# A change to a kernel

A Trainium2 kernel in raw Bass for eight cores. Each change is traced through the code before it is run; then its result is given, and at the end why.

## The inputs

From the reference program:

~~~python
D_MODEL = 2048
BATCH = 8
SEQ = 2048
DEPTH = 1
N_META = 16
D_RNN = D_MODEL
N_RNN_BLOCKS = 8
RNN_BLOCK = D_RNN // N_RNN_BLOCKS
CONV_WIDTH = 4
LRU_C = 8.0
LRU_MIN_RAD = 0.9
LRU_MAX_RAD = 0.999
HEAD_DIM = 64
N_Q_HEADS = D_MODEL // HEAD_DIM
N_KV_HEADS = N_Q_HEADS // 8
GROUP = N_Q_HEADS // N_KV_HEADS
D_ATTN = N_Q_HEADS * HEAD_DIM
D_KV = N_KV_HEADS * HEAD_DIM
WINDOW = 128
BLOCK = 128
ROPE_THETA = 10000.0
NEG_INF = -1e30
N_BRANCHES = 2
LN_EPS = 1e-5
DEEPNORM_ALPHA = (2.0 * DEPTH) ** 0.25
DEEPNORM_BETA = (8.0 * DEPTH) ** -0.25
OFF_GR = D_RNN
OFF_Q = 2 * D_RNN
OFF_K = OFF_Q + D_ATTN
OFF_V = OFF_K + D_KV
OFF_GA = OFF_V + D_KV
OFF_G = OFF_GA + D_ATTN
D_IN = OFF_G + N_BRANCHES * D_MODEL
kernel_name = "hybrid_rglru_swa_sink_gated_merge"
def setup_inputs(seed: int = 0) -> dict:
    key = jax.random.key(seed)
    ks = jax.random.split(key, 24)
    f32 = jnp.float32
    nrm = lambda k, shape, scale: jax.random.normal(k, shape, f32) * scale
    u = jax.random.uniform(ks[12], (DEPTH, D_RNN), f32, LRU_MIN_RAD, LRU_MAX_RAD)
    s_rad = u ** (1.0 / LRU_C)
    lru_lambda = jnp.log(s_rad) - jnp.log1p(-s_rad)
    return {
        "x": jax.random.normal(ks[0], (BATCH, SEQ, D_MODEL), f32),
        "meta_tokens": nrm(ks[1], (N_META, D_MODEL), 1.0),
        "ln_emb_g": 1.0 + nrm(ks[2], (D_MODEL,), 0.01),
        "ln_emb_b": nrm(ks[3], (D_MODEL,), 0.01),
        "w_in": nrm(ks[4], (DEPTH, D_MODEL, D_IN), D_MODEL ** -0.5),
        "b_in": nrm(ks[5], (DEPTH, D_IN), 0.01),
        "conv_w": nrm(ks[6], (DEPTH, CONV_WIDTH, D_RNN), CONV_WIDTH ** -0.5),
        "conv_b": nrm(ks[7], (DEPTH, D_RNN), 0.01),
        "w_ra": nrm(ks[8], (DEPTH, N_RNN_BLOCKS, RNN_BLOCK, RNN_BLOCK), RNN_BLOCK ** -0.5),
        "b_ra": nrm(ks[9], (DEPTH, D_RNN), 0.01),
        "w_ri": nrm(ks[10], (DEPTH, N_RNN_BLOCKS, RNN_BLOCK, RNN_BLOCK), RNN_BLOCK ** -0.5),
        "b_ri": nrm(ks[11], (DEPTH, D_RNN), 0.01),
        "lru_lambda": lru_lambda,
        "sinks": nrm(ks[13], (DEPTH, N_Q_HEADS), 0.5),
        "w_rnn_out": nrm(ks[14], (DEPTH, D_RNN, D_MODEL), D_RNN ** -0.5 * DEEPNORM_BETA),
        "w_attn_out": nrm(ks[15], (DEPTH, D_ATTN, D_MODEL), D_ATTN ** -0.5 * DEEPNORM_BETA),
        "w_o": nrm(ks[16], (DEPTH, D_MODEL, D_MODEL), D_MODEL ** -0.5 * DEEPNORM_BETA),
        "b_o": nrm(ks[17], (DEPTH, D_MODEL), 0.01),
        "ln_g": 1.0 + nrm(ks[18], (DEPTH, D_MODEL), 0.01),
        "ln_b": nrm(ks[19], (DEPTH, D_MODEL), 0.01),
    }
~~~

## The kernel

This version passes the check below. Parts that the changes do not touch are left out, as marked.

~~~python
import contextlib
import numpy as np
import ml_dtypes
import concourse.bass as bass
import concourse.mybir as mybir
from concourse.bass_utils import run_bass_kernel_spmd
F32 = mybir.dt.float32
BF16 = mybir.dt.bfloat16
AF = mybir.ActivationFunctionType
ALU = mybir.AluOpType
D = 2048
SEQ = 2048
NMETA = 16
NT = 1024
OFF_GR, OFF_Q, OFF_K, OFF_V, OFF_GA, OFF_G = 2048, 4096, 6144, 6400, 6656, 8704
D_IN = 12800
LN_EPS = 1e-5
# ... lines 18 to 23 stand in the diff
CHUNKS_M = [((0, 348), (348, 346), (694, 346)), ((0, 512), (512, 512))]
OFFS = (NMETA, 0)
class Signal:
    def __init__(self, sem, counts):
        self.sem = sem
        self.counts = counts
        self.n = 0
    def step(self, key, by=1):
        self.n += by
        self.counts[key] = self.n
        return by
# ... lines 35 to 40 left out
    def wait_ge(self, signal, key):
        v = signal.at(key)
        if v > self.upto.get(id(signal), 0):
            self.upto[id(signal)] = v
            self.e.wait_ge(signal.sem, v)
class Plan:
    def __init__(self):
        self.steps = []
        self.bank = {}
# ... lines 50 to 53 left out
        self.zpool = [0, 1, 2]
        self.zc = self.sc = self.wc = self.mc = 0
        self.in_slot = [None] * RING
        for ps in range(2):
            self.one(ps)
    def add(self, *step):
        self.steps.append(step)
    def z(self, key, tile=None):
        self.zc += 1
        self.bank[key] = self.zpool[self.zc % len(self.zpool)]
# ... lines 64 to 66 left out
    def s(self, key):
        self.sc += 1
        self.bank[key] = 3 + self.sc % 3
# ... lines 70 to 83 left out
    def rope(self, *key):
        self.number("rope", key)
# ... lines 86 to 102 stand in the diff
            while pace[0] >= 1.0:
                pace[0] -= 1.0
# ... lines 105 to 119 left out
                pump()
            self.rope(ps, "k", c)
# ... lines 122 to 149 stand in the diff
            for k in waiting[1]:
                self.add("silu3", k)
            waiting[1] = waiting[0]
# ... lines 153 to 250 left out
        self.zpool = [0, 1, 2]
        if ps == 0:
# ... lines 253 to 262 left out
            for bi in range(9):
# ... lines 264 to 290 left out
                    q_tiles(0, 0)
                    q_chunk(0, 0, 0)
# ... lines 293 to 298 stand in the diff
            self.add("carry", 0)
# ... lines 300 to 305 stand in the diff
            k_chunk(0)
            k_chunk(1)
            for p in range(2):
                q_tiles(0, p)
# ... lines 310 to 317 stand in the diff
            q_chunk(kh + 1, 0, 0)
            q_chunk(kh + 1, 0, 1)
            ga_tile(4 * kh + 4)
# ... lines 321 to 348 left out
        self.zpool = [0, 1, 2, 6, 7]
# ... lines 350 to 368 left out
        self.zpool = [0, 1, 2, 3, 4, 5]
# ... lines 370 to 378 left out
        self.zpool = [0, 1, 2, 3, 4, 5, 6, 7]
# ... lines 380 to 382 left out
        for tb in range(3):
# ... lines 384 to 388 left out
        for tb in range(3):
            out(tb, 0)
            out(tb, 1)
        for tb in range(3):
# ... lines 393 to 397 left out
        for tb in range(3, 8):
# ... lines 399 to 402 left out
    plan = Plan()
# ... lines 404 to 406 left out
def emit(plan, counts):
    nc = bass.Bass("TRN2", target_bir_lowering=False)
    def din(name, shape, dt=F32):
        return nc.dram_tensor(name, list(shape), dt, kind="ExternalInput").ap()
# ... lines 411 to 420 left out
    ge_d = din("ge_bc", [128, D])
    be_d = din("be_bc", [128, D])
    bo_d = din("bo_bc", [128, D])
    lg_d = din("lg_bc", [128, D])
# ... lines 425 to 432 stand in the diff
    sbuf = nc.alloc_sbuf_tensor_at("s_all", [128, (END - BASE) // 4], F32, offset=BASE)[:]
    def sb(shape, dt, off):
        n = int(np.prod(shape)) * (2 if dt == BF16 else 4)
        assert BASE <= off and off + n <= END and off % 32 == 0, (off, n)
        w0, cnt = (off - BASE) // 4, int(np.prod(shape))
        v = sbuf[:, w0:w0 + (n + 3) // 4]
        if dt == BF16:
            v = v.bitcast(BF16)
        v = v[:, 0:cnt]
        if len(shape) == 2:
            v = v.rearrange("p (a b) -> p a b", a=shape[0])
        elif len(shape) == 3:
            v = v.rearrange("p (a b c) -> p a b c", a=shape[0], b=shape[1])
        return v
    top = [BASE]
    def bump(shape, dt):
        n = int(np.prod(shape)) * (2 if dt == BF16 else 4)
        t = sb(shape, dt, top[0])
# ... lines 451 to 467 stand in the diff
    rs_all = bump([17], F32)
    stats = [bump([4, 6], F32) for i in range(2)]
# ... lines 470 to 479 stand in the diff
    wg = [bump([2, 2, 256], BF16) for i in range(2)]
    stg = sb([16, 128], BF16, top[0] - 4096)
    HT0 = top[0]
    OG0 = HT0 + 33280
    AT0 = OG0 + 32768
    MX0 = AT0 + 32768
    F0 = MX0 + 32768
    FE = F0 + (END - F0) // 32 * 32
    regs = [HT0, OG0]
    HT = [sb([16, NMETA + NT], BF16, HT0), sb([16, NT], BF16, OG0)]
    OG = [sb([16, NT], BF16, OG0), sb([16, NT], BF16, HT0)]
    AT = sb([16, NT], BF16, AT0)
    MX = sb([16, NT], BF16, MX0)
    xb = [sb([D], F32, AT0 + 8192 * i) for i in range(4)]
    xn = [sb([D], F32, OG0 + 8192 * i) for i in range(3)]
    Qg = [sb([4, NT], BF16, MX0), sb([4, NT], BF16, MX0 + 24576)]
# ... lines 496 to 510 stand in the diff
    xc = sb([2, WX], F32, MX0 + 8352)
    xcb = sb([2, WX], BF16, MX0 + 16672)
    s1b = [sb([512], F32, MX0 + 20832 + 2048 * i) for i in range(2)]
    tr = [sb([WX], F32, MX0 + 24928), sb([WX], F32, F0)]
# ... lines 515 to 517 left out
    G2, B2 = sb([D], F32, F0), sb([D], F32, F0 + 8192)
    xj = [sb([D], F32, F0 + 16384 + 8192 * i) for i in range(2)]
    hj = sb([D], BF16, F0 + 32768)
    wo01 = sb([2, 16, 512], BF16, F0)
# ... lines 522 to 528 stand in the diff
        pe_z = signal("pe_dense_done")
        pe_t = signal("pe_turned")
        pe_s = signal("pe_scores_done")
        pe_o = signal("pe_heads_done")
# ... lines 533 to 535 left out
        act_p = signal("act_probabilities")
# ... lines 537 to 540 left out
        act_const = signal("act_const")
        act_stg = signal("act_stage_full")
        dve_init = signal("dve_init")
# ... lines 544 to 546 left out
        dve_v = signal("dve_v_written")
        dve_rope = signal("dve_rope")
        dve_mask = signal("dve_masked")
        dve_head = signal("dve_heads_out")
        dve_silu = signal("dve_silu")
        dve_carry = signal("dve_carry")
# ... lines 553 to 559 left out
        dve_o = signal("dve_output")
        held = signal("pool_held")
        x_in = [signal(f"x_in{i}") for i in range(4)]
        c_in = {n: signal("in_" + n) for n in ("cln", "sink", "cst", "cstb", "cos0", "sin0", "cos1", "sin1", "wvf", "gain", "bias", "shift")}
# ... lines 564 to 572 left out
        y_out = [signal(f"y_out{i}") for i in range(3)]
        y_part = [signal(f"y_part{i}") for i in range(4)]
        def move_of(key):
            return moved[plan.nth["move", key] % MOVES]
# ... lines 577 to 581 left out
        def wide_v(ps):
            return wv_f if ps == 0 else wv2[plan.slot[1, "v"] // 2]
# ... lines 584 to 590 left out
        def tensor_program(e):
            w = Once(e)
            freed = {}
            def h_ready(ps, c1, kc):
                if ps == 0:
                    bi = max(0, (c1 - NMETA + 127) // 128)
                    w.wait_ge(dve_h, (bi, 0))
                    w.wait_ge(act_h, (bi, 3))
                elif kc % 4 == 0:
                    w.wait_ge(h_in[kc // 4], 0)
            def take(b):
                for signal_, key in freed.get(b, ()):
                    w.wait_ge(signal_, key)
            def dense(key, tile):
# ... lines 605 to 621 left out
                elif kind == "y":
                    which, c, h = key[2:]
                    wt, src = wz[plan.slot[tile]], (AT, OG[ps])[which]
# ... lines 625 to 631 left out
                    for kc in range(16):
                        mm = e.matmul(bank, lhsT=wt[:, kc, :], rhs=src[:, kc, 512 * h:512 * h + 512], start=kc == 0, stop=kc == 15)
                    mm.then_inc(pe_z.sem, pe_z.step(key))
# ... lines 635 to 646 stand in the diff
                    wait_weights(w, tile)
# ... lines 648 to 654 stand in the diff
                    tb, cg = key[2:]
                    wo = wo01[:, cg] if cg < 2 else wo23[ps][:, cg - 2]
                    w.wait_ge(dve_y, (ps, "mx", 15, 1))
                    take(b)
                    for kc in range(16):
                        if kc % 4 == 0:
                            w.wait_ge(wo_in[kc // 4], (ps, cg, kc // 4))
                        mm = e.matmul(bank, lhsT=MX[:, kc, tb * 128:tb * 128 + 128], rhs=wo[:, kc, :], start=kc == 0, stop=kc == 15)
                    mm.then_inc(pe_z.sem, pe_z.step(key))
                    freed[b] = [(dve_o, key)]
            for kind, *rest in plan.steps:
# ... lines 666 to 668 left out
                elif kind == "turn":
# ... lines 670 to 672 left out
                    w.wait_ge(c_in["cln"], 0)
                    w.wait_ge(dve_norm, (bi, 2))
                    take(b)
                    for j in range(4):
                        kc = 4 * g + j
                        mm = e.transpose(out=BK[b][:, j * 128:j * 128 + n], in_=xn[bi % 3][0:n, kc * 128:kc * 128 + 128], identity=identf[0:n, 0:n])
# ... lines 679 to 735 stand in the diff
                elif kind == "gate":
                    ps, _, ft, gi, c = key
                    nb, f2 = ft // 2, ft % 2
                    cs, n = CHUNKS_M[ps][c]
# ... lines 740 to 743 left out
                    for kc in range(2):
                        mm = e.matmul(BK[b][:, 0:n], lhsT=wg[nb % 2][:, gi, kc, f2 * 128:f2 * 128 + 128], rhs=xcb[:, kc, cs:cs + n], start=kc == 0, stop=kc == 1)
# ... lines 746 to 756 left out
        def scalar_program(e):
# ... lines 758 to 763 left out
            for kind, *rest in plan.steps:
# ... lines 765 to 771 left out
                elif kind == "leave" and key[1] > 0:
# ... lines 773 to 775 left out
                    for j in range(4):
                        kc = 4 * g + j
                        a = e.activation(out=HT[0][:, kc, col0:col0 + n], in_=BK[plan.bank[0, "t", bi, g]][:, j * 128:j * 128 + n], func=AF.Identity,
                                         scale=ge_c[:, kc:kc + 1], bias=be_c[:, kc:kc + 1])
                    a.then_inc(act_h.sem, act_h.step((bi, g)))
                elif kind == "consts":
# ... lines 782 to 813 stand in the diff
                    w.wait_ge(pe_o, (ps, kh, n, 1))
                    if n >= 2 or kh > 0:
                        w.wait_ge(dve_head, (ps, kh, n - 2, 1) if n >= 2 else (ps, kh - 1, n + 6, 1))
                    e.activation(out=lt, in_=BK[7], func=AF.Ln).then_inc(act_r.sem, act_r.step((ps, kh, n, 0)))
                    w.wait_ge(act_r, (ps, kh, n, 0))
                    e.activation(out=lt, in_=lt, func=AF.Exp, scale=-1.0).then_inc(act_r.sem, act_r.step((ps, kh, n, 1)))
                elif kind == "silu2":
                    i = plan.nth["ga", key] % 2
                    w.wait_ge(dve_silu, key + (1,))
                    e.activation(out=gs[i], in_=gz[i], func=AF.Exp, scale=-1.0).then_inc(act_silu.sem, act_silu.step(key + (0,)))
# ... lines 824 to 826 left out
                    e.activation(out=gs[i], in_=gs[i], func=AF.Exp, scale=-1.0).then_inc(act_silu.sem, act_silu.step(key + (2,)))
                elif kind == "xr":
                    ps, _, ft, c = key
                    cs, n = CHUNKS_M[ps][c]
                    w.wait_ge(pe_z, key)
# ... lines 832 to 838 stand in the diff
                    ps, _, ft, gi, c = key
                    f2 = ft % 2
                    cs, n = CHUNKS_M[ps][c]
                    table("exp_and_others")
                    w.wait_ge(dve_carry, "halves")
# ... lines 844 to 914 left out
        def vector_program(e):
            w = Once(e)
            def block_stats(x, n, st_, mv, sig, key):
                for j in range(4):
                    e.bn_stats(out=st_[0:n, j, :], in_=x[0:n, j * 512:(j + 1) * 512]).then_inc(sig.sem, sig.step((key, j)))
                w.wait_ge(sig, (key, 3))
                e.bn_aggr(out=mv, in_=st_[0:n].rearrange("p a b -> p (a b)")).then_inc(sig.sem, sig.step((key, 4)))
            def v4(a):
                return a.rearrange("p (a b) -> p a b", a=4)
            for kind, *rest in plan.steps:
                key = rest[0]
# ... lines 926 to 933 stand in the diff
                    if key >= 2:
# ... lines 935 to 955 left out
                elif kind == "meta_h":
                    w.wait_ge(dve_h, (0, 0))
# ... lines 958 to 976 stand in the diff
                    cs, n = (CHUNKS_M if key[1] == "k" else CHUNKS)[ps][c]
                    t = TK if key[1] == "k" else TQ + 4 * key[2] + 2 * key[3]
                    bA, bB = bin_c[:, t:t + 1], bin_c[:, t + 1:t + 2]
# ... lines 980 to 983 left out
                    t1, t2, t3, t4 = [r[:, 0:n] for r in rt]
                    w.wait_ge(c_in["cst"], 0)
# ... lines 986 to 991 left out
                    e.scalar_tensor_tensor(out=t4, in0=zA, scalar=bA, in1=sin, op0=ALU.add, op1=ALU.mult).then_inc(dve_rope.sem, dve_rope.step(key + (1,)))
                    w.wait_ge(pe_z, key + (1,))
                    e.scalar_tensor_tensor(out=t2, in0=zB, scalar=bB, in1=sin, op0=ALU.add, op1=ALU.mult).then_inc(dve_rope.sem, dve_rope.step(key + (2,)))
                    e.scalar_tensor_tensor(out=t3, in0=zB, scalar=bB, in1=cos, op0=ALU.add, op1=ALU.mult).then_inc(dve_rope.sem, dve_rope.step(key + (3,)))
# ... lines 996 to 998 left out
                    e.tensor_tensor(out=d[:, 0, 0:n], in0=t1, in1=t2, op=ALU.subtract).then_inc(dve_rope.sem, dve_rope.step(key + (4,)))
                    w.wait_ge(dve_rope, key + (3,))
# ... lines 1001 to 1025 stand in the diff
                    dst = OG[ps][:, 4 * kh:4 * kh + 4, n * 128:n * 128 + 128]
                    w.wait_ge(pe_o, key + (0,))
                    w.wait_ge(act_r, key + (1,))
                    if kh == 0:
                        e.tensor_tensor(out=dst, in0=v4(BK[6]), in1=v4(lt), op=ALU.mult).then_inc(dve_head.sem, dve_head.step(key + (1,)))
# ... lines 1031 to 1045 left out
                elif kind == "silu3":
# ... lines 1047 to 1050 left out
                    if j < 4:
# ... lines 1052 to 1054 left out
                        e.tensor_tensor(out=dst, in0=gs[i], in1=dst, op=ALU.mult).then_inc(dve_silu.sem, dve_silu.step(key + (4,)))
                    else:
                        e.tensor_tensor(out=dst, in0=gz[i], in1=gs[i], op=ALU.mult).then_inc(dve_silu.sem, dve_silu.step(key + (3,)))
                    dve_silu.counts[plan.nth["ga", key]] = dve_silu.n
                elif kind == "halo":
                    ps, ft = key
# ... lines 1061 to 1067 stand in the diff
                    e.tensor_copy(out=xr[:, ft % 2, 0:3], in_=halo[:, ft, :]).then_inc(dve_conv.sem, dve_conv.step((ps, ft, "in")))
                elif kind == "conv":
# ... lines 1070 to 1084 left out
                    e.tensor_copy(out=halo[:, ft, :], in_=xr[:, f2, W:W + 3]).then_inc(dve_conv.sem, dve_conv.step((ps, ft, "halo")))
# ... lines 1086 to 1103 left out
                        e.memset(a2[:, :, 0:1], 1.0).then_inc(dve_u.sem, dve_u.step((ps, "first", nb)))
# ... lines 1105 to 1145 left out
                            dve_y.sem, dve_y.step((ps, "mx", c, h)))
# ... lines 1147 to 1260 left out
        def sync_program(e):
            w = Once(e)
            def load_x(bi):
                src, n = x_block(bi)[:2]
                e.dma_start(out=xb[bi % 4][0:n, :], in_=src).then_inc(x_in[bi % 4].sem, x_in[bi % 4].step(bi, 16))
            def load(name, key, dst, src):
                e.dma_start(out=dst, in_=src).then_inc(c_in[name].sem, c_in[name].step(key, 16))
            for kind, *rest in plan.steps:
                key = rest[0]
                if kind == "start":
# ... lines 1271 to 1277 stand in the diff
                    load("cstb", 0, cstb[:], cb_d)
                elif kind == "normal" and key + 4 < 9:
# ... lines 1280 to 1285 left out
                elif kind == "move":
                    ps = key[0]
                    i = plan.nth["move", key]
                    sig, d = moved[i % MOVES], ab[plan.nth["rope", key] % 2]
                    if i >= MOVES:
                        w.wait_ge(sig, i - MOVES)
                    w.wait_ge(dve_rope, key + (5,))
                    if ps == 1:
                        w.wait_ge(pe_z, (0, "o", 7, 3))
# ... lines 1295 to 1300 stand in the diff
                                src = d[kh * 32:kh * 32 + 32, a, 0:n]
# ... lines 1302 to 1315 stand in the diff
                                e.dma_start(out=Qg[kh % 2][r0:r0 + 32, 2 * p + hh // 2, c0:c0 + n], in_=d[hh * 32:hh * 32 + 32, a, 0:n]).then_inc(sig.sem, sig.step(key, 16))
                    sig.counts[i] = sig.n
# ... lines 1318 to 1404 left out
def _host_layout(inp):
# ... lines 1406 to 1412 left out
    for kh in range(4):
        for p in range(2):
            for A in range(2):
                for hh in range(4):
                    c0 = OFF_Q + (8 * kh + 4 * p + hh) * 64 + 32 * A
                    order += list(range(c0, c0 + 32))
    for A in range(2):
        for kh in range(4):
            c0 = OFF_K + kh * 64 + 32 * A
# ... lines 1422 to 1424 left out
    tiles = lambda w: np.ascontiguousarray(w.reshape(16, 128, -1, 128).transpose(2, 1, 0, 3))
    bins = np.zeros((128, 100), f)
    bins[:, 0:98] = cols(b_in[order])
# ... lines 1428 to 1446 stand in the diff
    ang = (pos[None, :] * inv[:, None]).astype(f)
    cst = np.zeros((128, 516), f)
# ... lines 1449 to 1457 left out
    common = {
# ... lines 1459 to 1470 left out
        "lg_bc": bc(inp["ln_g"][0]),
# ... lines 1472 to 1478 stand in the diff
    for b in range(8):
        m = dict(common)
        m["x"] = np.ascontiguousarray(x[b])
# ... lines 1482 to 1489 left out
~~~

## The check

Each version is built for the chip and then run in the instruction-level simulator with its race detector on. The run must end, and the outputs must be finite and agree with the reference within bounds. A version can fail by a data race, a semaphore race, a deadlock, NaN or inf, wrong values, a read of memory that it has not written, or a refusal by the build. The simulator fills memory that was never written with NaN and refuses most reads of bytes that still belong to an earlier tile.

## Change 1, to the kernel above

~~~diff
--- before.py
+++ after.py
@@ -18,6 +18,7 @@
 ALPHA = 2.0 ** 0.25
 RING = 4
 MOVES = 12
+KW = 64 + 128 + NT + 64
 BASE, END = 20608, 229368
 TQ, TK, TGA, TGR, TMG = 32, 48, 50, 16, 66
 CHUNKS = [((NMETA, 512), (NMETA + 512, 512)), ((0, 512), (512, 512))]
@@ -86,17 +87,13 @@
         self.add("rope", key)
         self.move(key)
     def one(self, ps):
-        late, items = [], []
+        items = []
         pace = [0.0, 1.0]
         def item():
-            ready = late[:]
-            late.clear()
             if items:
                 items.pop(0)()
-            for s in ready:
-                self.add(*s)
         def drain():
-            while items or late:
+            while items:
                 item()
         def pump():
             pace[0] += pace[1]
@@ -122,28 +119,20 @@
         def v_block(b):
             self.z((ps, "v", b), (ps, "v"))
             self.add("v", (ps, "v", b))
-        def scores(kh, n, which):
-            for half in range(2):
-                self.s((ps, "s", kh, n, which, half))
-            self.add("scores", (ps, kh, n, which))
-            late.append(("mask", (ps, kh, n, which)))
-        def meta_scores(kh, n):
-            self.s((ps, "s", kh, n, "meta"))
-            self.add("meta", (ps, kh, n))
-        def even(kh, n):
+        def early(kh, n):
             if n < 8:
-                scores(kh, n, 0)
-                meta_scores(kh, n)
-        def odd(kh, n):
-            if n < 8 and (ps, n) != (0, 0):
-                scores(kh, n, 1)
+                self.add("scores", (ps, kh, n))
             if n > 0:
                 self.add("weighted", (ps, kh, n - 1))
-                late.append(("heads", (ps, kh, n - 1)))
+        def later(kh, n):
+            if n < 8:
+                self.add("mask", (ps, kh, n))
+            if n > 0:
+                self.add("heads", (ps, kh, n - 1))
         def attention(kh, groups):
             for n in range(9):
-                items.append(lambda n=n: even(kh, n))
-                items.append(lambda n=n: odd(kh, n))
+                items.append(lambda n=n: early(kh, n))
+                items.append(lambda n=n: later(kh, n))
             pace[:] = [0.0, 18.0 / groups]
         waiting = [[], []]
         def ga_step(key=None):
@@ -293,6 +282,7 @@
                 if bi == 7:
                     k_chunk(1)
             v_block(7)
+            v_block(8)
             self.add("consts", 0)
             k_chunk(2)
             q_chunk(0, 0, 1)
@@ -300,6 +290,7 @@
             q_tiles(0, 1)
             q_chunk(0, 1, 0)
             q_chunk(0, 1, 1)
+            self.add("values", 0)
         else:
             k_tiles()
             self.add("tables", 1)
@@ -310,8 +301,11 @@
                 q_chunk(0, p, 0)
                 q_chunk(0, p, 1)
             self.w((ps, "v"), wide=True)
-            for b in range(8):
+            for b in range(9):
                 v_block(b)
+            self.add("carry", 1)
+            self.add("values", 1)
+        self.zpool = [0, 1]
         for kh in range(3):
             attention(kh, (16.0, 16.0, 14.0)[kh])
             q_tiles(kh + 1, 0)
@@ -425,8 +419,8 @@
     lb_d = din("lb_bc", [128, D])
     cos_d = din("cos_t", [128, NMETA + SEQ])
     sin_d = din("sin_t", [128, NMETA + SEQ])
-    sink_d = din("sink_rows", [8, 512])
-    cb_d = din("cst_b", [128, 384 + 512], BF16)
+    sink_d = din("sink_rows", [2, 32])
+    cb_d = din("cst_b", [128, 384 + 320], BF16)
     out_d = nc.dram_tensor("out", [SEQ, D], F32, kind="ExternalOutput").ap()
     r_d = nc.dram_tensor("r_s", [SEQ, D], F32, kind="Internal").ap()
     ht_d = nc.dram_tensor("ht_s", [128, 16, NT], BF16, kind="Internal").ap()
@@ -451,17 +445,17 @@
         top[0] += (n + 31) // 32 * 32
         return t
     cst = bump([516], F32)
-    cstb = bump([896], BF16)
+    cstb = bump([704], BF16)
     cln = bump([160], F32)
     identf, ge_c, be_c = cln[:, 0:128], cln[:, 128:144], cln[:, 144:160]
     bin_c, convw, convb = cst[:, 0:100], cst[:, 100:164], cst[:, 164:180]
     hbra, hbri, lam, bv_bc = cst[:, 180:196], cst[:, 196:212], cst[:, 212:228], cst[:, 228:484]
-    identb, mask_c, mask_p = cstb[:, 0:128], cstb[:, 128:256], cstb[:, 256:384]
-    ON = cstb[:, 384:896].rearrange("p (a b) -> p a b", a=8)
+    identb, mask_m, mask_x = cstb[:, 0:128], cstb[:, 128:256], cstb[:, 256:384]
+    sum_m, sum_m0, sum_x1, sum_x0, sum_x00 = [cstb[:, 384 + 64 * i:448 + 64 * i] for i in range(5)]
     hbin_c = bump([100], F32)
     cl, hcl = bump([16], F32), bump([16], F32)
     eps_t, one_t = bump([1], F32), bump([1], F32)
-    ones = bump([64], BF16)
+    sinks = bump([4, 8], F32)
     halo = bump([16, 3], F32)
     hlast = bump([16], F32)
     mv_all = bump([17, 2], F32)
@@ -470,10 +464,9 @@
     sums = [bump([4, 6], F32) for i in range(3)]
     smean = [bump([4], F32) for i in range(2)]
     KTP = bump([4, 128], BF16)
-    VtP = bump([4, 64], BF16)
-    KM = bump([4, 48], BF16)
-    VM = bump([4, 2, 64], BF16)
-    PM = [bump([512], BF16) for i in range(2)]
+    VtP = bump([2, 4, 64], BF16)
+    KM = bump([4, 64], BF16)
+    VM = bump([4, 64], BF16)
     ring0 = top[0]
     wz = [bump([16, 128], BF16) for i in range(4)]
     wv2 = [sb([16, 256], BF16, ring0 + 8192 * i) for i in range(2)]
@@ -496,15 +489,17 @@
     cosT = sb([NMETA + NT], F32, MX0 + 8192)
     sinT = sb([NMETA + NT], F32, MX0 + 8192 + 4160)
     ab = [sb([2, 512], BF16, MX0 + 16512 + 2048 * i) for i in range(2)]
-    hTm = sb([16, 48], BF16, MX0 + 16512 + 4096)
+    hTm = sb([16, 80], BF16, MX0 + 16512 + 4096)
     rt = [sb([512], F32, F0 + 2048 * i) for i in range(4)]
     gz = [sb([512], F32, F0 + 8192 + 4096 * i) for i in range(2)]
     gs = [sb([512], F32, F0 + 8192 + 4096 * i + 2048) for i in range(2)]
     wv_f = sb([16, 256], BF16, F0 + 8192)
-    KT = sb([4, NT], BF16, F0 + 20800)
-    Vt = sb([8, 4, 64], BF16, F0 + 28992)
-    PT = [[sb([2, 512], BF16, F0 + 33088 + 4096 * i + 2048 * j) for j in range(2)] for i in range(2)]
-    lts = [sb([512], F32, F0 + 41280), sb([512], F32, F0 + 18432)]
+    KT = sb([4, KW], BF16, F0 + 20480)
+    Vt = sb([10, 4, 64], BF16, F0 + 30720)
+    PT = [[sb([2, 512], BF16, F0 + 35840 + 4096 * i + 2048 * j) for j in range(2)] for i in range(2)]
+    lts = [sb([512], F32, F0 + 44032), sb([512], F32, F0 + 18432)]
+    MKX = sb([4, 8, 128], BF16, AT0 + 8192)
+    VX = [sb([8, 4, 64], BF16, AT0 + 16384 + 4096 * i) for i in range(2)]
     ogt = sb([512], F32, F0 + 16384)
     WX = NMETA + NT
     xr = sb([2, 3 + WX], F32, MX0)
@@ -522,7 +517,12 @@
     wo23 = [sb([2, 16, 512], BF16, regs[i]) for i in range(2)]
     ry = [sb([D], F32, AT0 + 8192 * i) for i in range(3)]
     LG, LB = sb([D], F32, AT0 + 24576), sb([D], F32, FE - 8192)
-    BK = [nc.alloc_psum_tensor(f"ps{i}", [128, 512], F32)[:] for i in range(8)]
+    psum = nc.alloc_psum_tensor("ps", [128, 4096], F32)[:]
+    BK = [psum[:, 512 * i:512 * i + 512] for i in range(8)]
+    SM, SX = psum[:, 1024:2048], psum[:, 2048:3072]
+    def two_part(t, c0, c1):
+        a = t[:, c0:c0 + 64]
+        return bass.AP(a.tensor, a.offset, [list(a.ap[0]), [c1 - c0, 2], [1, 64]])
     with contextlib.ExitStack() as st:
         def signal(name):
             return Signal(st.enter_context(nc.semaphore(name)), counts.setdefault(name, {}))
@@ -635,12 +635,14 @@
                     freed[b] = [(dve_y, key)]
                 elif kind == "v":
                     blk = key[2]
-                    c0 = OFFS[ps] + 128 * blk
+                    t0, t1 = max(128 * blk - 64, 0), min(128 * blk + 64, NT)
+                    r0 = 64 if blk == 0 else 0
+                    c0, c1 = OFFS[ps] + t0, OFFS[ps] + t1
                     wait_weights(w, tile)
                     take(b)
                     for kc in range(16):
-                        h_ready(ps, c0 + 128, kc)
-                        mm = e.matmul(bank[:, 0:256], lhsT=HT[ps][:, kc, c0:c0 + 128], rhs=wide_v(ps)[:, kc, :], start=kc == 0, stop=kc == 15)
+                        h_ready(ps, c1, kc)
+                        mm = e.matmul(bank[r0:r0 + t1 - t0, 0:256], lhsT=HT[ps][:, kc, c0:c1], rhs=wide_v(ps)[:, kc, :], start=kc == 0, stop=kc == 15)
                     mm.then_inc(pe_z.sem, pe_z.step(key))
                     freed[b] = [(dve_v, key)]
                 elif kind == "vm":
@@ -648,7 +650,7 @@
                     w.wait_ge(dve_carry, "meta_h")
                     take(b)
                     for kc in range(16):
-                        mm = e.matmul(bank[0:48, 0:256], lhsT=hTm[:, kc, :], rhs=wide_v(ps)[:, kc, :], start=kc == 0, stop=kc == 15)
+                        mm = e.matmul(bank[0:80, 0:256], lhsT=hTm[:, kc, :], rhs=wide_v(ps)[:, kc, :], start=kc == 0, stop=kc == 15)
                     mm.then_inc(pe_z.sem, pe_z.step(key))
                     freed[b] = [(dve_v, key)]
                 else:
@@ -679,57 +681,49 @@
                     mm.then_inc(pe_t.sem, pe_t.step((bi, g)))
                     freed[b] = [(dve_h, (bi, 0))] if g == 0 else [(act_h, (bi, g))]
                 elif kind == "scores":
-                    ps, kh, n, which = key
+                    ps, kh, n = key
                     q, q0 = Qg[kh % 2], n * 128
                     for p in range(2):
                         mk = (ps, "q", kh, p, n // 4)
                         w.wait_ge(move_of(mk), mk)
                     for c in range(len(CHUNKS_M[ps])):
                         w.wait_ge(move_of((ps, "k", c)), (ps, "k", c))
-                    if ps == 1:
-                        w.wait_ge(dve_carry, "keys")
-                    if which == 0:
-                        ks = KT[:, kh, q0:q0 + 128]
-                    else:
-                        ks = KT[:, kh, q0 - 128:q0] if n > 0 else KTP[:, kh, :]
-                    banks = [plan.bank[ps, "s", kh, n, which, half] for half in range(2)]
+                    w.wait_ge(dve_carry, ("keys", ps))
+                    c0 = 64 + 128 * n
                     for half in range(2):
                         r0 = 64 * half
-                        take(banks[half])
-                        e.matmul(BK[banks[half]].rearrange("p (a b) -> p a b", a=4), lhsT=ks[r0:r0 + 64, :], rhs=q[r0:r0 + 64, :, q0:q0 + 128],
-                                 start=True, stop=True).then_inc(pe_s.sem, pe_s.step((ps, "s", kh, n, which, half)))
-                        freed[banks[half]] = [(act_p, (ps, kh, n, which, half))]
-                elif kind == "meta":
-                    ps, kh, n = key
-                    b = plan.bank[ps, "s", kh, n, "meta"]
-                    take(b)
-                    w.wait_ge(dve_init, "init")
-                    e.matmul(BK[b][0:48, :].rearrange("p (a b) -> p a b", a=4), lhsT=KM[:, kh, :], rhs=Qg[kh % 2][:, :, n * 128:n * 128 + 128],
-                             start=True, stop=True).then_inc(pe_s.sem, pe_s.step((ps, "s", kh, n, "meta")))
-                    freed[b] = [(act_p, (ps, kh, n, "meta"))]
+                        take(2 + half)
+                        e.matmul(BK[2 + half].rearrange("p (a b) -> p a b", a=4), lhsT=KT[r0:r0 + 64, kh, c0 + 64:c0 + 192], rhs=q[r0:r0 + 64, :, q0:q0 + 128],
+                                 start=True, stop=True).then_inc(pe_s.sem, pe_s.step(key + ("m",)))
+                        freed[2 + half] = [(act_p, key + (0,))]
+                    for j in range(2):
+                        for half in range(2):
+                            r0 = 64 * half
+                            take(4 + half)
+                            mm = e.matmul(BK[4 + half].rearrange("p (a b) -> p a b", a=4)[:, :, 64 * j:64 * j + 64],
+                                          lhsT=two_part(KT[r0:r0 + 64, kh, :], c0 + 192, KW - 64) if j else two_part(KT[r0:r0 + 64, kh, :], 0, c0),
+                                          rhs=q[r0:r0 + 64, :, q0 + 64 * j:q0 + 64 * j + 64], start=True, stop=True)
+                    mm.then_inc(pe_s.sem, pe_s.step(key + ("x",)))
+                    for half in range(2):
+                        freed[4 + half] = [(act_p, key + (1,))]
                 elif kind == "weighted":
                     ps, kh, n = key
                     alone = (ps, n) == (0, 0)
-                    ptc, ptp = PT[n % 2]
-                    pm = PM[n % 2]
-                    vc = Vt[:, n, kh, :]
-                    vp = Vt[:, n - 1, kh, :] if n > 0 else VtP[:, kh, :]
-                    w.wait_ge(dve_v, (ps, "v", n))
-                    w.wait_ge(act_p, (ps, kh, n, "meta"))
-                    w.wait_ge(act_const, "sinks")
-                    w.wait_ge(dve_mask, (ps, kh, n, 0))
-                    if not alone:
-                        w.wait_ge(dve_mask, (ps, kh, n, 1))
+                    pm, px = PT[n % 2]
+                    px = px.rearrange("p h (a b) -> p h a b", a=4)
+                    w.wait_ge(dve_v, (ps, "v", min(n + 1, 8)))
+                    w.wait_ge(dve_carry, ("values", ps))
+                    w.wait_ge(dve_mask, key + (1,))
                     for b, den in ((7, 1), (6, 0)):
                         take(b)
                         for half in range(2):
-                            e.matmul(BK[b][64 * half:64 * half + 64, :], lhsT=ones[:] if den else vc, rhs=ptc[:, half, :], start=True, stop=False)
-                        if not alone:
+                            e.matmul(BK[b][64 * half:64 * half + 64, :], lhsT=(sum_m0 if alone else sum_m) if den else Vt[:, n + 1, kh, :], rhs=pm[:, half, :],
+                                     start=True, stop=False)
+                        for j in range(2):
                             for half in range(2):
-                                e.matmul(BK[b][64 * half:64 * half + 64, :], lhsT=ones[:] if den else vp, rhs=ptp[:, half, :], start=False, stop=False)
-                        for half in range(2):
-                            mm = e.matmul(BK[b][64 * half:64 * half + 64, :], lhsT=ON[0:72, 2 * kh + half, :] if den else VM[0:72, kh, half, :],
-                                          rhs=pm[0:72, :], start=False, stop=True)
+                                mm = e.matmul(BK[b][64 * half:64 * half + 64, :].rearrange("p (a b) -> p a b", a=4)[:, :, 64 * j:64 * j + 64],
+                                              lhsT=(sum_x1 if j else sum_x00 if alone else sum_x0) if den else VX[j][:, n, kh, :],
+                                              rhs=px[:, half, :, 64 * j:64 * j + 64], start=False, stop=j == 1)
                         mm.then_inc(pe_o.sem, pe_o.step((ps, kh, n, den)))
                     freed[7] = [(act_r, (ps, kh, n, 0))]
                     freed[6] = [(dve_head, (ps, kh, n, 1))]
@@ -782,32 +776,29 @@
                     table("natural_log_exp_and_others")
                     w.wait_ge(c_in["sink"], 0)
                     w.wait_ge(c_in["cst"], 0)
-                    w.wait_ge(dve_init, "init")
-                    for i in range(2):
-                        e.activation(out=PM[i][64:72, :], in_=lts[0][64:72, :], func=AF.Exp).then_inc(act_const.sem, act_const.step("sinks"))
                     e.activation(out=cl[:], in_=lam, func=AF.Exp, scale=-1.0).then_inc(act_const.sem, act_const.step("exp"))
                     w.wait_ge(act_const, "exp")
                     e.activation(out=cl[:], in_=cl[:], func=AF.Ln, bias=one_t[:]).then_inc(act_const.sem, act_const.step("ln"))
                 elif kind == "tables" and key == 1:
                     table("natural_log_exp_and_others")
+                elif kind == "carry":
+                    w.wait_ge(c_in["sink"], 0)
+                    w.wait_ge(dve_carry, ("masks", key))
+                    for j in range(2):
+                        r = 32 + 64 * j
+                        e.activation(out=MKX[r:r + 1, :, :, 64 * j:64 * j + 64].rearrange("p a b c -> p (a b) c"),
+                                     in_=sinks[r:r + 1].rearrange("p a b -> p (a b)").unsqueeze(2).broadcast_to([1, 32, 64]), func=AF.Exp).then_inc(
+                            act_const.sem, act_const.step(("sinks", key)))
                 elif kind == "scores":
-                    ps, kh, n, which = key
-                    pt = PT[n % 2][which]
+                    ps, kh, n = key
                     if ps == 1:
                         w.wait_ge(dve_o, (0, 7, 0))
                     if n >= 2 or kh > 0:
                         w.wait_ge(pe_o, (ps, kh, n - 2, 0) if n >= 2 else (ps, kh - 1, n + 6, 0))
-                    for half in range(2):
-                        w.wait_ge(pe_s, (ps, "s", kh, n, which, half))
-                        e.activation(out=pt[:, half, :], in_=BK[plan.bank[ps, "s", kh, n, which, half]], func=AF.Exp, scale=0.125).then_inc(
-                            act_p.sem, act_p.step((ps, kh, n, which, half)))
-                elif kind == "meta":
-                    ps, kh, n = key
-                    if n >= 2 or kh > 0:
-                        w.wait_ge(pe_o, (ps, kh, n - 2, 0) if n >= 2 else (ps, kh - 1, n + 6, 0))
-                    w.wait_ge(pe_s, (ps, "s", kh, n, "meta"))
-                    e.activation(out=PM[n % 2][0:48, :], in_=BK[plan.bank[ps, "s", kh, n, "meta"]][0:48, :], func=AF.Exp, scale=0.125).then_inc(
-                        act_p.sem, act_p.step((ps, kh, n, "meta")))
+                    for which in range(2):
+                        w.wait_ge(pe_s, key + ("mx"[which],))
+                        e.activation(out=PT[n % 2][which].rearrange("p a b -> p (a b)"), in_=(SM, SX)[which], func=AF.Exp, scale=0.125).then_inc(
+                            act_p.sem, act_p.step(key + (which,)))
                 elif kind == "weighted":
                     ps, kh, n = key
                     lt = lts[n % 2]
@@ -832,7 +823,7 @@
                     if ft >= 2:
                         w.wait_ge(dve_conv, (ps, ft - 2))
                     else:
-                        w.wait_ge(pe_s, (ps, "s", 2, 7, 1, 1))
+                        w.wait_ge(pe_s, (ps, 2, 7, "x"))
                     e.activation(out=xr[:, ft % 2, 3 + cs:3 + cs + n], in_=BK[plan.bank[key]][:, 0:n], func=AF.Identity, bias=bin_c[:, ft:ft + 1]).then_inc(
                         act_z.sem, act_z.step(key))
                 elif kind == "gate":
@@ -926,8 +917,8 @@
                 if kind == "start":
                     e.memset(eps_t[:], LN_EPS)
                     e.memset(one_t[:], 1.0).then_inc(dve_init.sem, dve_init.step("eps"))
-                    for t, v in ((ones, 1.0), (halo, 0.0), (hlast, 0.0), (VM, 0.0), (KM, 0.0), (hTm, 0.0), (PM[0], 0.0), (PM[1], 0.0)):
-                        e.memset(t[:], v).then_inc(dve_init.sem, dve_init.step("init"))
+                    for t in (halo, hlast, VM, KM, hTm):
+                        e.memset(t[:], 0.0).then_inc(dve_init.sem, dve_init.step("init"))
                 elif kind == "stats":
                     _, n, _, slot = x_block(key)
                     w.wait_ge(x_in[key % 4], key)
@@ -958,19 +949,20 @@
                     w.wait_ge(act_h, (0, 3))
                     w.wait_ge(dve_init, "init")
                     e.tensor_copy(out=hTm[:, :, 0:16], in_=HT[0][:, :, 0:16])
-                    e.tensor_copy(out=hTm[:, :, 32:48], in_=HT[0][:, :, 0:16]).then_inc(dve_carry.sem, dve_carry.step("meta_h"))
+                    e.tensor_copy(out=hTm[:, :, 64:80], in_=HT[0][:, :, 0:16]).then_inc(dve_carry.sem, dve_carry.step("meta_h"))
                 elif kind == "v":
                     ps, _, b = key
                     w.wait_ge(pe_z, key)
                     w.wait_ge(c_in["cst"], 0)
-                    e.tensor_tensor(out=Vt[:, b, :, :], in0=v4(BK[plan.bank[key]][:, 0:256]), in1=v4(bv_bc), op=ALU.add).then_inc(dve_v.sem, dve_v.step(key))
+                    r0, r1 = 64 if b == 0 else 0, 64 if b == 8 else 128
+                    e.tensor_tensor(out=Vt[r0:r1, b + 1, :, :], in0=v4(BK[plan.bank[key]][r0:r1, 0:256]), in1=v4(bv_bc[r0:r1]), op=ALU.add).then_inc(dve_v.sem, dve_v.step(key))
                 elif kind == "vm":
                     w.wait_ge(pe_z, key)
                     w.wait_ge(c_in["cst"], 0)
                     w.wait_ge(dve_init, "init")
                     for half in range(2):
-                        r0 = half * 32
-                        e.tensor_tensor(out=VM[r0:r0 + 16, :, half, :], in0=v4(BK[plan.bank[key]][r0:r0 + 16, 0:256]), in1=v4(bv_bc[r0:r0 + 16]),
+                        r0 = half * 64
+                        e.tensor_tensor(out=VM[r0:r0 + 16, :, :], in0=v4(BK[plan.bank[key]][r0:r0 + 16, 0:256]), in1=v4(bv_bc[r0:r0 + 16]),
                                         op=ALU.add).then_inc(dve_v.sem, dve_v.step(key))
                 elif kind == "rope":
                     ps, c = key[0], key[-1]
@@ -1001,25 +993,52 @@
                     e.tensor_tensor(out=d[:, 1, 0:n], in0=t3, in1=t4, op=ALU.add).then_inc(dve_rope.sem, dve_rope.step(key + (5,)))
                     dve_rope.counts[i] = dve_rope.n
                 elif kind == "carry":
-                    w.wait_ge(move_of((0, "k", 2)), (0, "k", 2))
-                    for kh in range(4):
-                        e.tensor_copy(out=KTP[:, kh, :], in_=KT[:, kh, NT - 128:NT])
-                    w.wait_ge(dve_v, (0, "v", 7))
-                    e.tensor_copy(out=VtP[:], in_=Vt[:, 7, :, :]).then_inc(dve_carry.sem, dve_carry.step("keys"))
-                    w.wait_ge(act_const, "ln")
-                    e.tensor_scalar(out=hcl[:], in0=cl[:], scalar1=-4.0, scalar2=None, op0=ALU.mult)
-                    e.tensor_scalar(out=cl[:], in0=cl[:], scalar1=-8.0, scalar2=None, op0=ALU.mult)
-                    e.tensor_scalar(out=hbin_c[:], in0=bin_c, scalar1=0.5, scalar2=None, op0=ALU.mult)
-                    e.tensor_scalar(out=hbra, in0=hbra, scalar1=0.5, scalar2=None, op0=ALU.mult)
-                    e.tensor_scalar(out=hbri, in0=hbri, scalar1=0.5, scalar2=None, op0=ALU.mult).then_inc(dve_carry.sem, dve_carry.step("halves"))
+                    ps = key
+                    end = 64 + 128 + NT
+                    if ps == 0:
+                        w.wait_ge(move_of((0, "k", 2)), (0, "k", 2))
+                        w.wait_ge(dve_init, "init")
+                        e.memset(KT[:, :, 64:192], 0.0)
+                        e.memset(Vt[:, 0, :, :], 0.0)
+                        e.memset(Vt[0:64, 1, :, :], 0.0)
+                        e.tensor_copy(out=KTP[:], in_=KT[:, :, end - 128:end])
+                        w.wait_ge(dve_v, (0, "v", 8))
+                        e.tensor_copy(out=VtP[:], in_=Vt[:, 8:10, :, :])
+                        w.wait_ge(act_const, "ln")
+                        e.tensor_scalar(out=hcl[:], in0=cl[:], scalar1=-4.0, scalar2=None, op0=ALU.mult)
+                        e.tensor_scalar(out=cl[:], in0=cl[:], scalar1=-8.0, scalar2=None, op0=ALU.mult)
+                        e.tensor_scalar(out=hbin_c[:], in0=bin_c, scalar1=0.5, scalar2=None, op0=ALU.mult)
+                        e.tensor_scalar(out=hbra, in0=hbra, scalar1=0.5, scalar2=None, op0=ALU.mult)
+                        e.tensor_scalar(out=hbri, in0=hbri, scalar1=0.5, scalar2=None, op0=ALU.mult).then_inc(dve_carry.sem, dve_carry.step("halves"))
+                    else:
+                        e.tensor_copy(out=KT[:, :, 64:192], in_=KTP[:])
+                        e.tensor_copy(out=Vt[:, 0, :, :], in_=VtP[:, 0, :, :])
+                        e.tensor_copy(out=Vt[0:64, 1, :, :], in_=VtP[0:64, 1, :, :])
+                    for c0 in (0, end):
+                        e.tensor_copy(out=KT[:, :, c0:c0 + 64], in_=KM[:]).then_inc(dve_carry.sem, dve_carry.step(("keys", ps)))
+                    w.wait_ge(c_in["cstb"], 0)
+                    if ps == 1:
+                        for tb in range(5, 8):
+                            w.wait_ge(y_out[tb % 3], (0, tb))
+                        w.wait_ge(dve_o, (0, 7, 0))
+                    e.tensor_copy(out=MKX[:].rearrange("p a b c -> p (a b) c"), in_=mask_x.unsqueeze(1).broadcast_to([128, 32, 128])).then_inc(
+                        dve_carry.sem, dve_carry.step(("masks", ps)))
+                elif kind == "values":
+                    w.wait_ge(dve_v, (key, "v", 8))
+                    w.wait_ge(dve_carry, ("masks", key))
+                    vm = VM[:].unsqueeze(1)
+                    e.tensor_copy(out=VX[0][0:64], in_=vm[0:64].broadcast_to([64, 8, 4, 64]))
+                    e.tensor_copy(out=VX[1][64:128], in_=vm[64:128].broadcast_to([64, 8, 4, 64]))
+                    e.tensor_copy(out=VX[0][64:128], in_=Vt[64:128, 0:8, :, :])
+                    e.tensor_copy(out=VX[1][0:64], in_=Vt[0:64, 2:10, :, :]).then_inc(dve_carry.sem, dve_carry.step(("values", key)))
                 elif kind == "mask":
-                    ps, kh, n, which = key
-                    pt = PT[n % 2][which]
-                    v = pt[:].rearrange("p h (a b) -> p (h a) b", a=4)
-                    w.wait_ge(c_in["cstb"], 0)
-                    w.wait_ge(act_p, key + (1,))
-                    e.tensor_tensor(out=v, in0=v, in1=(mask_c, mask_p)[which].unsqueeze(1).broadcast_to([128, 8, 128]), op=ALU.mult).then_inc(
-                        dve_mask.sem, dve_mask.step(key))
+                    ps, kh, n = key
+                    w.wait_ge(act_const, ("sinks", ps))
+                    for which in range(2):
+                        v = PT[n % 2][which].rearrange("p h (a b) -> p (h a) b", a=4)
+                        w.wait_ge(act_p, key + (which,))
+                        e.tensor_tensor(out=v, in0=v, in1=MKX[:, kh, :, :] if which else mask_m.unsqueeze(1).broadcast_to([128, 8, 128]), op=ALU.mult).then_inc(
+                            dve_mask.sem, dve_mask.step(key + (which,)))
                 elif kind == "heads":
                     ps, kh, n = key
                     lt = lts[n % 2]
@@ -1061,7 +1080,7 @@
                     if ft >= 2:
                         w.wait_ge(dve_conv, (ps, ft - 2))
                     else:
-                        w.wait_ge(pe_s, (ps, "s", 2, 7, 1, 1))
+                        w.wait_ge(pe_s, (ps, 2, 7, "x"))
                         if ps == 1:
                             w.wait_ge(dve_conv, (0, 14 + ft))
                     w.wait_ge(dve_init, "init")
@@ -1271,7 +1290,8 @@
                     load_x(0)
                     load("cln", 0, cln, cln_d)
                     load_x(1)
-                    load("sink", 0, lts[0][64:72, :], sink_d)
+                    for j in range(2):
+                        load("sink", 0, sinks[32 + 64 * j:33 + 64 * j].rearrange("p a b -> p (a b)"), sink_d[j:j + 1, :])
                     load("cst", 0, cst[:], cst_d)
                     load_x(2)
                     load_x(3)
@@ -1295,6 +1315,7 @@
                     if key[1] == "k":
                         cs, n = CHUNKS_M[ps][key[2]]
                         m = max(OFFS[ps] - cs, 0)
+                        c1 = 192 + cs - OFFS[ps]
                         w.wait_ge(dve_init, "init")
                         for kh in range(4):
                             for a in range(2):
@@ -1302,14 +1323,14 @@
                                 for half in range(2):
                                     r0 = half * 64 + a * 32
                                     if m:
-                                        e.dma_start(out=KM[r0:r0 + 32, kh, half * 32:half * 32 + NMETA], in_=src[:, 0:m]).then_inc(sig.sem, sig.step(key, 16))
-                                    e.dma_start(out=KT[r0:r0 + 32, kh, cs + m - OFFS[ps]:cs - OFFS[ps] + n], in_=src[:, m:n]).then_inc(sig.sem, sig.step(key, 16))
+                                        e.dma_start(out=KM[r0:r0 + 32, kh, 0:NMETA], in_=src[:, 0:m]).then_inc(sig.sem, sig.step(key, 16))
+                                    e.dma_start(out=KT[r0:r0 + 32, kh, c1 + m:c1 + n], in_=src[:, m:n]).then_inc(sig.sem, sig.step(key, 16))
                     else:
                         _, _, kh, p, c = key
                         cs, n = CHUNKS[ps][c]
                         c0 = cs - OFFS[ps]
                         if kh >= 2:
-                            w.wait_ge(pe_s, (ps, "s", kh - 2, 7, 1, 1))
+                            w.wait_ge(pe_s, (ps, kh - 2, 7, "x"))
                         for hh in range(4):
                             for a in range(2):
                                 r0 = (hh % 2) * 64 + a * 32
@@ -1428,19 +1449,15 @@
     conv_w = np.asarray(inp["conv_w"], f)[0]
     convw = conv_w.reshape(4, 16, 128).transpose(2, 1, 0).reshape(128, 64)
     sinks = np.asarray(inp["sinks"], f)[0]
-    sink_rows = np.zeros((8, 512), f)
-    for kh in range(4):
-        for half in range(2):
-            for i in range(4):
-                sink_rows[kh * 2 + half, i * 128:(i + 1) * 128] = sinks[8 * kh + 2 * i + half]
-    s = np.arange(128)[:, None]
+    sink_rows = np.broadcast_to(sinks.reshape(4, 4, 2).transpose(0, 2, 1).reshape(1, 32), (2, 32))
+    r = np.arange(128)[:, None]
     q = np.arange(128)[None, :]
-    on = np.zeros((128, 8, 64), f)
-    for v in range(8):
-        r0 = (v % 2) * 32
-        on[r0:r0 + 16, v, :] = 1.0
-        on[64 + v, v, :] = 1.0
-    cst_b = np.concatenate([np.eye(128, dtype=f), (s <= q).astype(f), (s > q).astype(f), on.reshape(128, 512)], axis=1)
+    lo, early = r < 64, q < 64
+    mask_m = np.where(lo, q - 64 < r, r - 64 <= q)
+    mask_x = np.where(early, (r < 16) | (r == 32) | (~lo & (q < r - 64)), (lo & (r <= q - 64)) | ((r >= 64) & (r < 80)) | (r == 96))
+    some = np.ones((1, 64), bool)
+    sums = [lo | ~lo, ~lo, lo | (r < 80) | (r == 96), (r < 16) | (r == 32) | ~lo, (r < 16) | (r == 32)]
+    cst_b = np.concatenate([np.eye(128, dtype=f), mask_m, mask_x] + [s & some for s in sums], axis=1)
     half = 32
     inv = (10000.0 ** (-np.arange(half, dtype=f) / half)).astype(f)
     pos = np.arange(NMETA + SEQ, dtype=f)
@@ -1472,7 +1489,7 @@
         "lb_bc": bc(inp["ln_b"][0]),
         "cos_t": np.ascontiguousarray(np.tile(np.cos(ang).astype(f), (4, 1))),
         "sin_t": np.ascontiguousarray(np.tile(np.sin(ang).astype(f), (4, 1))),
-        "sink_rows": sink_rows,
+        "sink_rows": np.ascontiguousarray(sink_rows),
         "cst_b": np.ascontiguousarray(cst_b.astype(ml_dtypes.bfloat16)),
     }
     maps = []
~~~

### Trace

1. Hunks in order.
- `KW` = 64+128+1024+64 = 1280. The plan drops `late`, and `early`/`later` replace `even`/`odd`.
- `v_block(8)` is added, with `values` steps, a `carry` 1, and zpool `[0, 1]` during attention.
- `sink_d` becomes [2,32] and `cstb` 704 wide. `sinks` is new, `VtP` is [2,4,64], `KM` and `VM` are 64 wide, and `PM`, `ones` and `ON` go.
- `hTm` is 80 wide. `KT`, `Vt`, `PT` and `lts` move, and `MKX` and `VX` are laid on AT0.
- PSUM is one tensor, with `SM` on banks 2-3 and `SX` on banks 4-5.
- PE `v`, `vm`, `scores` and `weighted` are rewritten, as are ACT `carry` and `scores`, and DVE `v`, `vm`, `carry`, `values` and `mask`.
- SP loads the sinks twice and shifts the key DMAs; the host masks and sums are new.

2. Space. The bumps are 2080+1408+640+416+128+64+128+192+64+160+96+192+288+64+1024+1024+512+512+16384+4096 = 29472. HT0 = 50080, OG0 = 83360, AT0 = 116128, MX0 = 148896, F0 = 181664. END−F0 = 47704, and `lts[0]` ends at F0+46080. KT 20480..30720, Vt ..35840 and PT ..44032 abut without overlap. `hTm` ends at MX0+23168, below `Qg[1]` at 24576. Space is sufficient.

3. Key geometry. Column 192 is token 0. For block n, `c0 = 64+128n`. The main tile `c0+64..c0+192` holds tokens 128n−64..128n+63. X for j=0 is meta plus tokens 128n−128..−65; X for j=1 is tokens 128n+64..+127 plus meta. At n=7, j=1 reads 1152..1216 and 1216..1280, inside KW. `mask_m` and `mask_x` give exactly q−127..q in both halves. Sinks sit at rows 32 and 96, where the K rows are zero, so exp gives 1 and MKX multiplies by exp(sink). The host order `transpose(0, 2, 1)` is [kh, half, i], matching `(h a)`. Values are right.

4. PSUM. Half 0 and half 1 of `scores` are different row tiles and go to different banks (2/3 and 4/5). For X, j=1's `start=True` clears bits, not data, as the Trainium skill's PSUM page says, so j=0's columns survive. In `weighted` the two halves are separate quadrants; the first matmul sets all 512 columns and the j matmuls add into 256 each. Could a dense tile sit in bank 2 when scores begin? `take(2 + half)` waits on its `freed` entry. An ACT read across two banks waits for `pe_s` "m" or "x" and is legal.

5. Order and deadlock. The plan runs scores n, weighted n−1, mask n, heads n−1. Weighted n−1 needs mask n−1, issued one `later` before; `take(6)` needs heads n−2, from the same earlier `later`. ACT scores n waits `pe_o` n−2. There is no cycle. ACT `carry` 0 waits on masks, whose DVE step waits on act "ln" from `consts`, placed earlier. For ps 1, `y_out` (0,5..7) covers all three `ry` buffers, two of which lie under MKX and VX.

6. Does `carry` 0 read KM before its DMA lands? KM is filled by move (0,"k",0), yet only (0,"k",2) is waited on directly. Rope destinations alternate over the two `ab` buffers, so two later ropes must outwait move k 0 on DVE. The line holding that wait is left out, so this rests on an unseen line and is not counted.

7. V rows. For b=0: tokens 0..63, `r0 = 64`, PSUM rows 64..127, evacuated to `Vt[64:128, 1]`. For b=4: all rows of Vt[5]. For b=8: t0=960, t1=1024, rows 0..63, evacuated by `r0, r1 = ... 64 if b == 8 else 128` to `Vt[0:64, 9]`. `h_ready` for b=8 asks bi=8, which exists. The memsets cover `Vt[:, 0]` and `Vt[0:64, 1]`. The unwritten remainder is therefore `Vt[64:128, 9]`.

8. Who reads that remainder? `values` takes `Vt[64:128, 0:8]` and `Vt[0:64, 2:10]`, which avoid it. `weighted` reads `Vt[:, n + 1, kh, :]`, at most slot 8. But `carry` 0 has `e.tensor_copy(out=VtP[:], in_=Vt[:, 8:10, :, :])` over all 128 partitions, so it reads rows 64..127 of slot 9 at bytes F0+35328..35840.

9. Could another buffer have written those bytes earlier? `rt`, `gz`, `gs` and `wv_f` end below F0+18432; `xb` and `xn` lie in AT0 and OG0. PT starts at F0+35840. `hj` at F0+32768..36864 does cover them, but it also covers part of Vt, so a write before the carry would need to precede the V blocks; no printed line does that. Hence the copy reads bytes never written, on every schedule. The value is discarded afterwards: `carry` 1 copies only `VtP[0:64, 1]`, so the outputs would not show it, yet the read itself is forbidden by the check.

10. Remaining places. `VX` under AT must not be overwritten by the recurrent part while head group 3 runs; that plan is left out. `two_part` rebuilds an AP from a bitcast view; how the dtype carries over is builder behaviour and not counted. DVE `values` waits ("masks"), whose increment follows the memsets, closing the same-engine read-after-write. Sink DMAs total 32 on one semaphore and the last count is waited on.

11. Weighing. Arithmetic, banks and waits hold as printed. The one certain defect is the full-partition `VtP` copy in `carry` 0, which takes 64 rows of slot 9 that no printed line writes; it comes before any attention output. The forecast is a refusal for reading unwritten memory, with doubt because the copied NaN is never used.

Verdict before the run: it reads memory that it has not written, or goes out of bounds (chance of passing: 32 in 100).

### Result

The version was refused by the build.

~~~text
AssertionError: matmul: the stationary operand (lhsT) lowers to [[104380, 64], [960, 2], [1, 64]], which must be a [K, M] pattern with exactly one free dimension (got 3 dims including the partition dim); slice or rearrange lhsT so its free dims merge (the compiler back end: "RHS AP can only have one free dimension")
  line 399, in build_program: emit(plan, counts)
  line 1410, in emit: @block.tensor
  line 1412, in _: tensor_program(e)
  line 703, in tensor_program: mm = e.matmul(BK[4 + half].rearrange("p (a b) -> p a b", a=4)[:, :, 64 * j:64 * j + 64],
~~~

## Trying a fix

The message says that `lhsT` has two free dimensions, `[960, 2]` and `[1, 64]`, where a matmul takes one. They come from `two_part` in the PE `scores` step, which the change added. At n=0, `c0` is 64. For j=0 the parts start at columns 0 and 64, 64 apart, so they can merge. For j=1 they start at 256 and `KW - 64` = 1216, which are 960 apart and cannot. A repair can give each 64-column part its own plain slice while keeping the score rows. One matmul per part does that: part 0 fills PSUM rows 0..63, part 1 rows 64..127. Packing the keys instead would need another buffer. Every other printed `lhsT` has one free dimension. The unwritten `VtP` source of steps 8 and 9 is mended as well.

~~~diff
--- before.py
+++ after.py
@@ -521,7 +521,4 @@
     BK = [psum[:, 512 * i:512 * i + 512] for i in range(8)]
     SM, SX = psum[:, 1024:2048], psum[:, 2048:3072]
-    def two_part(t, c0, c1):
-        a = t[:, c0:c0 + 64]
-        return bass.AP(a.tensor, a.offset, [list(a.ap[0]), [c1 - c0, 2], [1, 64]])
     with contextlib.ExitStack() as st:
         def signal(name):
@@ -701,7 +698,8 @@
                             r0 = 64 * half
                             take(4 + half)
-                            mm = e.matmul(BK[4 + half].rearrange("p (a b) -> p a b", a=4)[:, :, 64 * j:64 * j + 64],
-                                          lhsT=two_part(KT[r0:r0 + 64, kh, :], c0 + 192, KW - 64) if j else two_part(KT[r0:r0 + 64, kh, :], 0, c0),
-                                          rhs=q[r0:r0 + 64, :, q0 + 64 * j:q0 + 64 * j + 64], start=True, stop=True)
+                            for part, k0 in enumerate((c0 + 192, KW - 64) if j else (0, c0)):
+                                mm = e.matmul(BK[4 + half][64 * part:64 * part + 64, :].rearrange("p (a b) -> p a b", a=4)[:, :, 64 * j:64 * j + 64],
+                                              lhsT=KT[r0:r0 + 64, kh, k0:k0 + 64],
+                                              rhs=q[r0:r0 + 64, :, q0 + 64 * j:q0 + 64 * j + 64], start=True, stop=True)
                     mm.then_inc(pe_s.sem, pe_s.step(key + ("x",)))
                     for half in range(2):
@@ -1004,5 +1002,6 @@
                         e.tensor_copy(out=KTP[:], in_=KT[:, :, end - 128:end])
                         w.wait_ge(dve_v, (0, "v", 8))
-                        e.tensor_copy(out=VtP[:], in_=Vt[:, 8:10, :, :])
+                        e.tensor_copy(out=VtP[:, 0, :, :], in_=Vt[:, 8, :, :])
+                        e.tensor_copy(out=VtP[0:64, 1, :, :], in_=Vt[0:64, 9, :, :])
                         w.wait_ge(act_const, "ln")
                         e.tensor_scalar(out=hcl[:], in0=cl[:], scalar1=-4.0, scalar2=None, op0=ALU.mult)
~~~

Every X score `lhsT` is now a plain 64-column slice. The two parts write separate quadrants of one bank from one row tile, and the two halves keep separate banks. `start=True` leaves the data of the other columns, and the increment stays on the last matmul, so no count moves. The `VtP` copies take only written rows and keep all that `carry` 1 reads. The main risk is the reuse of AT under `MKX` and `VX`, which rests on left-out lines. Chance of passing: 57 in 100.

The patched version passed the check.

The run confirms that the patched version builds and passes the check; it was not run on a chip. The patch cures the fault: each key part is a plain slice, and the score rows, masks and waits stay as the change laid them out. It gives up the single matmul over both parts, so a block issues eight of these matmuls, not four. The `VtP` hunk was not tested alone, so no run proves its need.

## Why change 1 failed

The rule that decides the case is the build's own, printed in its message: the pattern of a stationary operand has the partition dim and one free dim. Two runs of columns meet it only where they touch.

Before the change no printed stationary operand joined two runs: `ks` was 128 adjacent columns of `KT`, or the 128 adjacent columns of one head in `KTP`, and the meta keys had a matmul of their own with `KM[:, kh, :]`.

On a chip. The build refuses this version, so no program exists and nothing reaches a chip.

The trace in hindsight. Step 10 met the operand and dropped it: "`two_part` rebuilds an AP from a bitcast view; how the dtype carries over is builder behaviour and not counted". It asked about dtype, never about the number of free dims, although `[c1 - c0, 2], [1, 64]` prints them. Step 3 took the columns of j = 1 only at n = 7, "1152..1216 and 1216..1280", the one trip where those two runs touch. Step 4 checked the banks of these matmuls but not their `lhsT`.

Steps 7 to 9 found a different suspect, `e.tensor_copy(out=VtP[:], in_=Vt[:, 8:10, :, :])`. Its row arithmetic recounts correctly, but the failing version stops in the build before any copy runs, and the patched version changes both places at once. So no run shows whether the simulator would refuse that copy. Step 9's "Hence the copy reads bytes never written, on every schedule" rests on left-out lines too. Step 11's "The one certain defect" is false: the operand's two free dims follow from the printed code. The space total of step 2 recounts to 29472.

To carry over. When a change feeds a matmul's `lhsT` from a hand-built access pattern, count its free dims on the trips where the pieces are not adjacent; the first or last trip can merge by chance.
